# A change to a kernel

A Trainium2 kernel in raw Bass. Each change is traced through the code before it is run; then its result is given, and at the end why.

## The inputs

From the reference program:

~~~python
D_MODEL = 1024
BATCH = 1
SEQ = 1024
DEPTH = 2
EXPAND = 2
MIX_WIDTH = EXPAND * D_MODEL
HG_WIDTH = MIX_WIDTH // 2
HG_HEAD_DIM = 128
HG_HEADS = HG_WIDTH // HG_HEAD_DIM
HG_CHUNK = 64
ATT_WIDTH = MIX_WIDTH - HG_WIDTH
ATT_HEAD_DIM = 64
ATT_HEADS = ATT_WIDTH // ATT_HEAD_DIM
ATT_KV_HEADS = max(1, ATT_HEADS // 8)
ATT_GROUP = ATT_HEADS // ATT_KV_HEADS
KV_WIDTH = ATT_KV_HEADS * ATT_HEAD_DIM
WINDOW = 128
ATT_BLOCK = 128
ATT_SCALE = 1.0 / math.sqrt(ATT_HEAD_DIM)
ROPE_THETA = 10000.0
NORM_EPS = 1e-6
NEG_INF = -1e30
LB_FLOOR = 1e-20
SPLIT_SIZES = (HG_WIDTH, HG_WIDTH, HG_WIDTH, HG_WIDTH, ATT_WIDTH, KV_WIDTH, KV_WIDTH, ATT_WIDTH)
IN_WIDTH = int(sum(SPLIT_SIZES))
SPLIT_POINTS = tuple(int(v) for v in np.cumsum(SPLIT_SIZES)[:-1])
MIX_WIDTH_2 = D_MODEL
FOURIER_WIDTH = MIX_WIDTH_2 // 2
ATTN_WIDTH = MIX_WIDTH_2 - FOURIER_WIDTH
N_FOURIER_GROUPS = 4
FOURIER_GROUP_DIM = FOURIER_WIDTH // N_FOURIER_GROUPS
N_ATTN_HEADS = 4
ROT_DIM = HEAD_DIM // 4
def setup_inputs(seed=0):
    out = dict(first_inputs(seed))
    for name, value in second_inputs(seed + 1).items():
        if name != "x":
            out[name + "_2"] = value
    return out
def setup_inputs(seed=0):
    import zlib
    import numpy as np
    out = dict(_drawn_inputs(seed))
    spreads = {}
    factors = {'lb_param': 7.05,
     'sinks': 5.858,
     'norm_gain_2': 4.693,
     'q_norm_gain_2': 8.0,
     'k_norm_gain_2': 8.0,
     'lambda_q1_2': 8.0,
     'lambda_q2_2': 2.694,
     'lambda_k2_2': 6.113,
     'subln_gain_2': 8.0}
    for name, (base, spread) in spreads.items():
        noise = np.random.default_rng([zlib.crc32(name.encode()), seed]).standard_normal(out[name].shape)
        drawn = base * np.exp(spread * noise) if base else spread * noise
        out[name] = jnp.asarray(drawn.astype(out[name].dtype))
    for name, factor in factors.items():
        out[name] = (out[name] * factor).astype(out[name].dtype)
    return out
~~~

## The kernel

This version passes the check below. Parts that the changes do not touch are left out, as marked.

~~~python
import math
from contextlib import ExitStack
import numpy as np
import concourse.bass as bass
import concourse.mybir as mybir
F32 = mybir.dt.float32
F32R = mybir.dt.float32r
I32 = mybir.dt.int32
ACT = mybir.ActivationFunctionType
ALU = mybir.AluOpType
AX_X = mybir.AxisListType.X
P = 128
D = 1024
DT = D // P
S = 1024
ST = S // P
META = 16
T2 = S + META
DEPTH = 2
EPS = 1e-6
LB_FLOOR = 1e-20
HEADS = 8
E_IN = 6400
COL_Q, COL_F, COL_I, COL_Z = 0, 1024, 2048, 3072
COL_QA, COL_KA, COL_VA, COL_ZA = 4096, 5120, 5248, 5376
MIX = 2048
CT = MIX // P
PAIRS = 8
# ... lines 29 to 32 left out
C_ID, C_ONES, C_BLK, C_CD, C_SD = [128 * i for i in range(5)]
# ... lines 34 to 55 left out
    half = 32
# ... lines 57 to 79 left out
    def link(instruction):
        count.n += 1
        instruction.then_inc(count.sem, 1)
        eng.wait_ge(count.sem, count.value)
    return link
SEMS_A = """const_in lvl_in par_in par_ready lb_diff lb_exp ch_used steps
xt_in0 xt_in1 xt_in2 xt_in3 xt_in4 xt_in5 xt_in6 xt_in7 std_ready h_ready tr_ready hi_ready lo_ready
# ... lines 87 to 103 stand in the diff
GROUPS = 4
HEADS2 = 4
HD2 = 64
CH2 = [(0, 348), (348, 346), (694, 346)]
NK2 = [(i * P, min(P, T2 - i * P)) for i in range(9)]
NF = T2 // 2 + 1
# ... lines 110 to 112 left out
CT2 = D // P
W_O2 = (3 * P, 3 * P, 2 * P + META)
SEMS_B = """b_lv_in b_wf_in b_metat_ready b_lsum_ready b_lexp_ready b_par_in b_xt_in b_std_ready b_h_ready b_tr_ready b_hi_ready b_lo_ready b_meta_ready
# ... lines 116 to 122 stand in the diff
I_F2 = 6 * GROUPS
LOG_EXP = "natural_log_exp_and_others"
PRO2 = "k0 k1 k2 q0 sk q1 q2 v0 sq v1 v2 vt g0 g1 g2"
STEPS2 = [[("k0", ""), ("k1", ""), ("k2", ""), ("sk", "q0"), ("q1", "q2"), ("sq", ""), ("w0", ""), ("", ""), ("w1", "")],
          [("v2", ""), ("k0", ""), ("vt k1", "k2"), ("sk", "q0"), ("q1", "q2"), ("sq", "g0"), ("g1", ""), ("g2", ""), ("w0", "")],
# ... lines 128 to 131 left out
def items2(text, own, other):
    items = []
    for name in text.split():
        kind, ch = (name, range(3)) if name in ("sk", "sq", "vt") else (name[0], [int(name[1])])
# ... lines 136 to 152 left out
I_B = I_F2 + len(ORDER2)
# ... lines 154 to 170 left out
def build(nc, x, w_in, w_out, g_pre, g_post, lb_param, g_head, sinks, meta, norm_gain2, w_in2, w_fourier, q_gain2, k_gain2,
          lambda_q1, lambda_k1, lambda_q2, lambda_k2, subln_gain, w_out2, consts, lvl_mask, rope_tab, lam_tab, rope2_tab, dft, out):
    ctx = ExitStack()
    with ctx:
        def sb(name, shape, dt=F32, scope=ctx):
            return scope.enter_context(nc.sbuf_tensor(name, shape, dt))
# ... lines 177 to 219 left out
        with ExitStack() as sA:
# ... lines 221 to 235 left out
            with ExitStack() as s2:
                catA = sb("catA", [P, PAIRS, S], F32, s2)
                with ExitStack() as s3:
                    KD = sb("KD", [P, 2, S], F32, s3)
                    VT = sb("VT", [P, ST, P], F32, s3)
                    QR = sb("QR", [P, 2, S], F32, s3)
                    RQ = sb("RQ", [P, S], F32, s3)
                    ropet = sb("ropet", [P, 2, S], F32, s3)
# ... lines 244 to 249 stand in the diff
                    XT2 = sb("XT2", [P, 2, D], F32, s4)
                    Y0 = sb("Y0", [P, ST, 512], F32, s4)
# ... lines 252 to 254 left out
        with ExitStack() as sB:
            GB = sb("GB", [P, 2, T2], F32, sB)
            KM = sb("KM", [P, 2, 2, T2], F32R, sB)
# ... lines 258 to 268 left out
                wfs = sb("wfs", [P, GROUPS, P], F32, s7)
                mtmp = sb("mtmp", [P, DT, META], F32, s7)
# ... lines 271 to 277 stand in the diff
                RT = sb("RT", [P, T2], F32, s8)
                rope2 = sb("rope2", [P, 2, T2], F32, s8)
                SP = sb("SP", [P, 2, 2, T2], F32, s8)
                A2T = sb("A2T", [P, 9, 3 * P], F32, s8)
                sqo = sb("sqo", [P, 3 * P], F32, s8)
# ... lines 283 to 289 left out
        psum = [banks[:, i, :] for i in range(8)]
# ... lines 291 to 295 left out
        def cc(col, n=P):
            return cst[:, col:col + n]
# ... lines 298 to 305 left out
        def apart(eng):
            eng.sem_inc(g("steps"), 1)
# ... lines 308 to 314 left out
        def _(sp):
            sp.dma_start(cst[:, :], consts).then_inc(g("const_in"), 16)
            sp.dma_start(xres[META:T2, :], x[0]).then_inc(g("const_in"), 16)
            sp.dma_start(xres[0:META, :], meta).then_inc(g("const_in"), 16)
            with nc.allow_non_contiguous_dma(reason="a few short parameter vectors"):
# ... lines 320 to 325 left out
                for c, gain in enumerate((q_gain2, k_gain2)):
                    for half in range(2):
                        sp.dma_start(qk_all[half * HD2:(half + 1) * HD2, :, c], gain.rearrange("l p -> p l")).then_inc(g("b_par_in"), 16)
# ... lines 329 to 331 left out
            def load(e, slot, L, col):
                sp.wait_ge(g("w_split"), e + 1)
                sp.dma_start(raw[:, slot, :].rearrange("p (t e) -> p t e", t=DT),
                             wi[bass.ds(L, 1), :, :, bass.ds(col, P)].rearrange("l p t e -> p (l t) e")).then_inc(g(f"w_in{slot}"), 16)
            with sp.Fori(0, DEPTH) as L:
                with sp.Fori(0, HEADS) as h:
                    for j, col in enumerate((COL_F, COL_Q, COL_I, COL_Z)):
                        load(L * W_A + h * 4 + j, j % 2, L, h * P + col)
                e0 = 4 * HEADS
                load(L * W_A + e0, 0, L, COL_KA)
# ... lines 342 to 366 stand in the diff
                        for j in range(2):
                            sp.wait_ge(g("w_split"), L * W_A + e0 + CT * dh + t * 2 + j + 1)
# ... lines 369 to 372 left out
            def load2(e, slot, L, col):
                sp.wait_ge(g("w_split"), DEPTH * W_A + e + 1)
                sp.dma_start(raw[:, slot, :].rearrange("p (t e) -> p t e", t=DT),
                             wi2[:, bass.ds(L, 1), :, bass.ds(col, P)].rearrange("p l t e -> p (l t) e")).then_inc(g(f"w_in{slot}"), 16)
            with sp.Fori(0, DEPTH) as L:
# ... lines 378 to 384 left out
                def out_in(n):
                    sp.wait_ge(g("w_split"), DEPTH * W_A + L * W_B + 2 * GROUPS + 4 * HEADS2 + n + 1)
                    sp.dma_start(raw[:, n % 2, :], wo2[bass.ds(L, 1), n, :, :].rearrange("l p e -> p (l e)")).then_inc(g(f"w_in{n % 2}"), 16)
                def rotate2(kind, h):
                    m = "qk".index(kind)
                    sp.wait_ge(g("qn_ready"), L * 2 * HEADS2 + 2 * h + 2 - m)
                    for base in (0, HD2):
                        for r in (0, 8):
                            sp.dma_start(RT[base + r:base + r + 8, :], QN[base + 8 - r:base + 16 - r, m, :]).then_inc(g("rb_in"), 16)
                def stack_keys(h):
                    sp.wait_ge(g("klo_ready"), L * HEADS2 + h + 1)
                    for c in range(2):
                        sp.dma_start(KM[HD2 - HD2 * c:2 * HD2 - HD2 * c, h % 2, c, :].bitcast(F32), QN[HD2 * c:HD2 * c + HD2, 1, :]).then_inc(g("kd2_in"), 16)
# ... lines 398 to 453 left out
        def _(pool):
# ... lines 455 to 468 left out
            def split_in(e, slot, used):
                if used is not None:
                    pool.wait_ge(g("proj_ready"), used)
                split(e, slot, whi[:, slot, :, :].rearrange("p t e -> p (t e)"), wlo[:, slot, :, :].rearrange("p t e -> p (t e)"), raw[:, slot, :])
            end_phase(pool, phase, "ph_pool")
            with pool.Fori(0, DEPTH) as L:
                o_own = own.enter(L, "pool_A")
                o_ph = phase.enter(L, "phases_A")
                i0 = L * I_A
# ... lines 478 to 524 left out
                e0 = 4 * HEADS
                split_in(L * WP_A + e0 // 2, 0, i0 + I_HEAD - 2)
                split_in(L * WP_A + e0 // 2, 1, i0 + I_HEAD)
                split_in(L * WP_A + e0 // 2 + 1, 0, i0 + I_HEAD + 2)
# ... lines 529 to 545 stand in the diff
                WL = H[:, 1, 0:CT * 512].rearrange("p (t e) -> p t e", t=CT)
                def out_weights(e, t, j):
                    split(e, j, WH[:, bass.ds(t, 1), :].rearrange("p t e -> p (t e)"),
                          WL[:, bass.ds(t, 1), :].rearrange("p t e -> p (t e)"), raw[:, j, 0:512])
                e0 = L * WP_A + e0 // 2
# ... lines 551 to 582 left out
            with pool.Fori(0, DEPTH) as L:
                o_own = own.enter(L, "pool_B")
                o_ph = phase.enter(L, "phases_B")
                i0 = L * I_B + DEPTH * I_A
# ... lines 587 to 655 left out
        def _(pe):
# ... lines 657 to 660 left out
            with pe.Fori(0, DEPTH) as L:
                o_ph = phase.enter(L, "phases_A")
                i0 = L * I_A
# ... lines 664 to 675 left out
                def project(e, slot, item, half, k0=0, k1=DT, bk=None):
                    if k0 == 0:
                        pe.wait_ge(g("w_split"), L * W_A + e + 3)
                        pe.wait_ge(g("proj_free"), i0 + item + 1)
                    for k in range(k0, k1):
                        a = k * T2 + 512 * half
                        for n, (w, part) in enumerate(((whi, 0), (whi, 1), (wlo, 0))):
                            last = nc.tensor.matmul(bank(half if bk is None else bk), w[:, slot, k, :], H[:, part, a:a + 512],
                                                    start=k == 0 and n == 0, stop=k == DT - 1 and n == 2)
                    if k1 == DT:
                        last.then_inc(g("proj_ready"), 1)
# ... lines 687 to 719 left out
                def head_sum(hh, half):
                    pe.wait_ge(g("sq_ready"), hh * 2 + half + 1)
                    nc.tensor.matmul(bank(7), cc(C_ONES), sqh[:, :], start=True, stop=True).then_inc(g("sum_ready"), 1)
# ... lines 723 to 730 left out
                e0 = 4 * HEADS
                it = I_HEAD
# ... lines 733 to 736 left out
                for half in range(2):
                    pe.wait_ge(g("proj_free"), i0 + I_HEAD + 3 + 3)
                    pe.wait_ge(g("proj_free"), i0 + it + 1)
                    for s in range(4):
                        last = nc.tensor.transpose(psum[half][:, s * P:s * P + P], QR[:, 1, (half * 4 + s) * P:(half * 4 + s) * P + P], ident)
# ... lines 742 to 754 stand in the diff
                        last = nc.tensor.matmul(psum[2 + 2 * (n % 2) + hp][:, 256 - (n + 1) * P + k0:256],
                                                QR[r, p % 2, n * P:n * P + P], KD[r, p // 4, k0:n * P + P], start=True, stop=True)
                    last.then_inc(g("sc_ready"), 1)
                def transposes(t):
                    m = t % 8
                    pe.wait_ge(g("p_ready"), L * PAIRS * 8 + t + 1)
                    pe.wait_ge(g("pt_ready"), L * PAIRS * 8 + t + 2)
# ... lines 762 to 765 left out
                    last.then_inc(g("prt_ready"), 1)
                def values(t):
                    p, m = divmod(t, 8)
                    kv = p // 4
                    pe.wait_ge(g("pt_ready"), L * PAIRS * 8 + t + 3)
                    if m % 4 == 0:
                        pe.wait_ge(g("cata_ready"), (L * PAIRS + p) * 2 + m // 4 + 2)
# ... lines 773 to 777 left out
                    if m % 4 == 3:
                        last.then_inc(g("oa_ready"), 1)
                pe.wait_ge(g("kd_in"), L * 64 + 64)
                for t in range(PAIRS * 8 + 2):
# ... lines 782 to 793 stand in the diff
                fence(pe, phase, "ph_pe")
                e0 += 2 + 2 * PAIRS
                for t in range(CT):
                    pe.wait_ge(g("w_split"), L * W_A + e0 + t + 3)
# ... lines 798 to 806 left out
                for s in range(ST):
                    pe.wait_ge(g("y0_ready"), L * ST + s + 1)
                    for t in range(CT):
# ... lines 810 to 812 left out
                        if s == 0:
                            pe.wait_ge(g("w_split"), L * W_A + e0 + CT + t + 3)
# ... lines 815 to 822 left out
            with pe.Fori(0, DEPTH) as L:
                o_ph = phase.enter(L, "phases_B")
                i0 = L * I_B + DEPTH * I_A
# ... lines 826 to 893 left out
                def third(e, slot, ch, bk):
                    pe.wait_ge(g("w_split"), L * W_B + DEPTH * W_A + e + 3)
# ... lines 896 to 901 left out
                def item(kind, h, ch):
                    n = ITEM2[(kind, h, ch)]
                    bk = psum[n % 2]
                    pe.wait_ge(g("proj_free"), i0 + n + 1)
# ... lines 906 to 908 left out
                    elif kind == "vt":
                        pe.wait_ge(g("proj_free"), i0 + ITEM2[("v", h, 2)] + 1 + 2)
# ... lines 911 to 913 left out
                    elif kind == "o":
                        pe.wait_ge(g("sqo_ready"), (L * HEADS2 + h) * 3 + ch + 1)
                        w = W_O2[ch]
                        last = nc.tensor.matmul(bk[:, 0:w], cc(C_ONES), sqo[:, 0:w], start=True, stop=True)
                    else:
                        a, w = CH2[ch]
                        pe.wait_ge(g("sq2_ready"), L * 2 * HEADS2 + 2 * h + 1 + (kind == "sq"))
                        last = nc.tensor.matmul(bk[:, 0:w], cc(C_BLK), SQ[:, a:a + w], start=True, stop=True)
                    last.then_inc(g("proj_ready"), 1)
                def scores2(t, k):
                    h, i = divmod(t, NB2)
# ... lines 925 to 937 stand in the diff
                    for n, tiles in enumerate(((0, 1, 2, 3), (4, 5, 6, 7), (8,))):
                        pe.wait_ge(g("t_free"), (L * NS2 + t) * 3 + n + 1)
                        if nq < P:
                            apart(pe)
                        for at, k in enumerate(tiles):
                            a, m = NK2[k]
                            last = nc.tensor.transpose(psum[5 + (3 * t + n) % 2][0:m, at * P:at * P + nq], SP[0:nq, t % 2, 0, a:a + m], ident[0:nq, 0:nq])
                        last.then_inc(g("t_ready"), 1)
                def values2(h, T):
                    pe.wait_ge(g("t_free"), (L * NS2 + h * NB2 + 3 * T + 3) * 3 + 2)
# ... lines 948 to 955 stand in the diff
                for t in range(NS2 + 2):
                    h, i = divmod(t, NB2)
# ... lines 958 to 984 left out
                pe.wait_ge(g("w_split"), DEPTH * W_A + L * W_B + W_B + 2)
# ... lines 986 to 1000 left out
        def _(act):
# ... lines 1002 to 1010 left out
            with act.Fori(0, DEPTH) as L:
                o_own = own.enter(L, "act_A")
                o_ph = phase.enter(L, "phases_A")
                i0 = L * I_A
# ... lines 1015 to 1034 left out
                def evac(item, bk, *steps):
                    act.wait_ge(g("proj_ready"), i0 + item + 1)
                    for out, func, scale in steps:
                        last = nc.scalar.activation(out, bank(bk), func, scale=scale)
                    last.then_inc(g("proj_free"), 1)
# ... lines 1040 to 1046 left out
                def head_log(h, par):
                    act.wait_ge(g("proj_free"), i0 + h * 8 + 2 + 2)
                    nc.scalar.activation(BB[:, par, :], BB[:, par, :], ACT.Ln, scale=lnscale[:, bass.ds(h, 1)],
                                         bias=lnbias[:, bass.ds(h, 1)]).then_inc(g("lnf_ready"), 1)
# ... lines 1051 to 1102 left out
                act.dma_start(ropet[:, :, :], rope_tab).then_inc(g("rope_in"), 16)
                it = I_HEAD
                halves = [slice(0, 512), slice(512, 1024)]
                for n in range(4):
                    evac(it + n, n % 2, (QR[:, n // 2, halves[n % 2]], ACT.Copy, 1.0))
                it += 4
# ... lines 1109 to 1119 stand in the diff
                        m = (t - 2) % 8
                        act.wait_ge(g("prt_ready"), L * PAIRS * 8 + t - 1)
                        a = P if m == 0 else 0
                        for hp in range(2):
                            last = nc.scalar.copy(PT[:, m % 2, 2 * hp:2 * hp + 2, :].rearrange("p a b -> p (a b)")[:, a:2 * P],
# ... lines 1125 to 1133 stand in the diff
                        st = stt[:, n % 2, :]
                        for hp in range(2):
# ... lines 1136 to 1145 stand in the diff
                def high(u):
                    if 2 <= u <= CT:
                        act.wait_ge(g("ch_used"), L * USES + u - 1)
                    elif u > CT and u % 2 == 0:
# ... lines 1150 to 1152 left out
                    dst = CHI[:, u % 2, :, :]
                    nc.scalar.copy(dst.rearrange("p t s -> p (t s)") if u < CT else dst, part_of(u)).then_inc(g("ch_ready"), 1)
# ... lines 1155 to 1180 left out
            with act.Fori(0, DEPTH) as L:
                o_own = own.enter(L, "act_B")
                o_ph = phase.enter(L, "phases_B")
                i0 = L * I_B + DEPTH * I_A
# ... lines 1185 to 1234 left out
                for gr in range(GROUPS):
# ... lines 1236 to 1246 left out
                    if gr < GROUPS - 1:
                        if gr:
                            act.wait_ge(g("cat_out"), (L * (CT2 - 1) + gr) * 16)
# ... lines 1250 to 1256 left out
                def take(kind, h, ch):
# ... lines 1258 to 1262 left out
                    if kind == "k" and ch == 0 and h:
                        act.wait_ge(g("kd2_in"), hn * 32)
                    if kind == "g" and ch == 0:
                        if h:
                            act.wait_ge(g("gate_ready"), hn)
# ... lines 1268 to 1273 stand in the diff
                            evac2(n, n % 2, VK[0:META, 8, :], P, p=META)
                    elif kind == "o":
                        w = W_O2[ch]
                        evac2(n, n % 2, rso[:, 0:w], w, ACT.Ln, 1.0 / P, eps[:, :])
                        act.wait_ge(g("proj_free"), i0 + n + 1 + 2)
                        nc.scalar.activation(rso[:, 0:w], rso[:, 0:w], ACT.Exp, scale=-0.5).then_inc(g("rso_ready"), 1)
# ... lines 1280 to 1283 left out
                    if ch == 2 and kind in ("sk", "sq"):
                        act.wait_ge(g("proj_free"), i0 + n + 1 + 2)
                        act.wait_ge(g("rp_ready"), 2 * hn + (kind == "sq"))
                        link(nc.scalar.activation(RT[:, :], SQ[:, :], ACT.Ln))
                        nc.scalar.activation(RT[:, :], RT[:, :], ACT.Exp, scale=-0.5).then_inc(g("rx_ready"), 1)
                    if ch == 2 and kind in ("k", "q"):
                        act.wait_ge(g("qn_ready"), 2 * hn + (kind == "q"))
                        act.wait_ge(g("proj_free"), i0 + n + 1 + 2)
                        nc.scalar.activation(SQ[:, :], QN[:, "qk".index(kind), :], ACT.Square).then_inc(g("sq2_ready"), 1)
                def gate_silu(h):
                    act.wait_ge(g("proj_free"), i0 + ITEM2[("g", h, 2)] + 1 + 2)
                    nc.scalar.activation(GB[:, 1, :], GB[:, 1, :], ACT.Silu).then_inc(g("z2_ready"), 1)
                    nc.scalar.preload_act_table_set(LOG_EXP)
                def high_keys(h):
                    act.wait_ge(g("rp_ready"), L * 2 * HEADS2 + 2 * h + 1)
                    if h >= 2:
                        act.wait_ge(g("s_ready"), (L * NS2 + (h - 1) * NB2) * 6)
# ... lines 1301 to 1321 left out
                for t in range(NS2 + 2):
# ... lines 1323 to 1336 left out
                    if 0 < t <= NS2:
                        b = (t - 1) % NB2
                        q0, nq = b % 3 * P, NK2[b][1]
# ... lines 1340 to 1347 left out
                    if t < NS2:
                        nq = NK2[i][1]
# ... lines 1350 to 1383 left out
        def _(dve):
# ... lines 1385 to 1405 left out
            with dve.Fori(0, DEPTH) as L:
                o_own = own.enter(L, "dve_A")
                o_ph = phase.enter(L, "phases_A")
                i0 = L * I_A
# ... lines 1410 to 1481 left out
                def head(h, par, nxt):
                    hh = L * HEADS + h
                    for c in range(NSLOT):
                        q = (c + 1) // 2 + 1
                        beside, late = [], c % 2 == 0
                        if q < 4 or nxt:
                            beside = weighted(hh * 4 + q, par if q < 4 else 1 - par, q % 4, late)
# ... lines 1489 to 1513 left out
                head(HEADS - 2, 0, True)
                head(HEADS - 1, 1, False)
# ... lines 1516 to 1532 stand in the diff
                        gated(p - 1, 1)
                    st, sp_ = stt[:, n % 2, :], stt[:, 1 - n % 2, :]
                    w = slice(P, 2 * P) if n == 0 else slice(0, 2 * P)
                    nw = P if n == 0 else 2 * P
                    wp = slice(P, 2 * P) if n == 1 else slice(0, 2 * P)
                    sk = sink[:, 2 * (p % PAIRS):2 * (p % PAIRS) + 2]
                    sm = SM[:, n % 2, :, w]
                    if t < PAIRS * 8:
                        mask = cst[:, C_MASK:C_MASK + 256][:, w].rearrange("p (o k) -> p o k", o=1).to_broadcast([P, 2, nw])
                        dve.wait_ge(g("sc_ready"), t0 + 1)
                        V.tensor_tensor(sm, banks[:, 2 + 2 * (n % 2):4 + 2 * (n % 2), w], mask, ALU.add).then_inc(g("sm_ready"), 1)
                    if t:
                        dve.wait_ge(g("ex_ready"), t0)
                        summed = mark(V.tensor_tensor(sp_[:, 8:10], sp_[:, 6:8], sp_[:, 4:6], ALU.add))
                    if t < PAIRS * 8:
                        dve.wait_ge(g("sm_ready"), t0 + 3)
# ... lines 1549 to 1555 left out
                    if t:
                        until(inverse)
                        for hp in range(2):
                            last = V.tensor_scalar(SM[:, 1 - n % 2, hp, wp], SM[:, 1 - n % 2, hp, wp], sp_[:, 10 + hp:11 + hp], None, ALU.mult)
                        last.then_inc(g("p_ready"), 1)
                    if t < PAIRS * 8:
# ... lines 1562 to 1567 stand in the diff
                def low(u):
                    dve.wait_ge(g("ch_ready"), L * 2 * CT + u + 1)
                    shape = (lambda ap: ap.rearrange("p t s -> p (t s)")) if u < CT else (lambda ap: ap)
                    V.tensor_tensor(shape(CLO[:, u % 2, :, :]), part_of(u), shape(CHI[:, u % 2, :, :]).bitcast(F32), ALU.subtract).then_inc(g("cl_ready"), 1)
                def finish(s):
# ... lines 1573 to 1579 left out
                    V.tensor_tensor(XT2[:, s % 2, 512:D], bank(s), XT2[:, s % 2, 512:D], ALU.add).then_inc(g("xo_ready"), 1)
# ... lines 1581 to 1590 left out
            with dve.Fori(0, DEPTH) as L:
                o_own = own.enter(L, "dve_B")
                o_ph = phase.enter(L, "phases_B")
                i0 = L * I_B + DEPTH * I_A
# ... lines 1595 to 1629 left out
                for m in range(2):
                    dve.wait_ge(g("tabh_ready"), L * 2 + m + 1)
                    V.tensor_tensor(TL[:, m, :], stage[:, :], TH[:, m, :].bitcast(F32), ALU.subtract).then_inc(g("tabl_ready"), 1)
# ... lines 1633 to 1637 left out
                def fold(gr):
                    dve.wait_ge(g("proj_free"), i0 + 6 * gr + 3 + 2)
# ... lines 1640 to 1643 left out
                for gr in range(GROUPS):
                    fold(gr)
                    for k, (j, n) in enumerate(((0, 2), (2, 2), (4, 1))):
                        dve.wait_ge(g("uh_ready"), (L * GROUPS + gr) * 3 + k + 1)
                        V.tensor_tensor(UL[:, j:j + n, :, :].rearrange("p j m e -> p (j m e)"), psum[4 + k][0:JP, 0:n * 2 * P],
                                        UH[:, j:j + n, :, :].rearrange("p j m e -> p (j m e)").bitcast(F32), ALU.subtract).then_inc(g("ul_ready"), 1)
# ... lines 1650 to 1653 left out
                    for f, (a, n) in enumerate(FCH):
                        last = V.tensor_tensor(QS[:, a:a + n], psum[4 + f][:, 0:n], QS[:, a:a + n], ALU.add)
                    link(last)
                    V.tensor_tensor(GB[:, gr % 2, 0:NF], GB[:, gr % 2, 0:NF], PM[:, 0:NF], ALU.mult)
                    V.tensor_tensor(GB[:, gr % 2, NF:T2], GB[:, gr % 2, NF:T2], QS[:, NF - 2:0:-1], ALU.mult).then_inc(g("fcat_ready"), 1)
                end_phase(dve, phase, "ph_dve")
# ... lines 1660 to 1665 stand in the diff
                    link(V.scalar_tensor_tensor(SQ[:, :], SQ[:, :], -0.5, RT[:, :], ALU.mult, ALU.mult))
                    link(V.tensor_tensor(SQ[:, :], SQ[:, :], RT[:, :], ALU.mult))
                    link(V.scalar_tensor_tensor(SQ[:, :], SQ[:, :], 1.5, RT[:, :], ALU.add, ALU.mult))
                    V.scalar_tensor_tensor(QN[:, m, :], QN[:, m, :], qkg[:, m:m + 1], SQ[:, :], ALU.mult, ALU.mult).then_inc(g("qn_ready"), 1)
                def roped2(kind):
# ... lines 1671 to 1674 left out
                    V.tensor_tensor(QN[:, m, :], QN[:, m, :], RT[:, :], ALU.add).then_inc(g("rp_ready"), 1)
                def low_keys(h):
                    dve.wait_ge(g("khi_ready"), L * HEADS2 + h + 1)
                    for c in range(2):
                        r = slice(HD2 * c, HD2 * c + HD2)
                        last = V.tensor_tensor(QN[r, 1, :].bitcast(F32R), QN[r, 1, :], KM[r, h % 2, c, :].bitcast(F32), ALU.subtract)
                    last.then_inc(g("klo_ready"), 1)
                def low_queries(h, part):
                    dve.wait_ge(g("qhi_ready"), L * 2 * HEADS2 + 2 * h + part + 1)
# ... lines 1684 to 1690 stand in the diff
                    j, c = divmod(k, 2)
                    a, n = CH2[j]
                    dve.wait_ge(g("s_ready"), (L * NS2 + t) * 6 + k + 1)
                    V.tensor_scalar(SP[0:nq, t % 2, c, a:a + n], psum[2 + k % 3][0:nq, 0:n], 1.0, None, ALU.mult, ALU.max,
                                    accum_out=st2[0:nq, t % 2, 3 * c + j:3 * c + j + 1]).then_inc(g("s_free"), 1)
                def combine(t):
                    nq = NK2[t % NB2][1]
                    st = st2[0:nq, t % 2, :]
                    dve.wait_ge(g("e_ready"), L * NS2 + t + 1)
# ... lines 1700 to 1702 left out
                    V.scalar_tensor_tensor(SP[0:nq, t % 2, 0, :], SP[0:nq, t % 2, 1, :], st[:, 14:15], SP[0:nq, t % 2, 0, :], ALU.mult, ALU.add).then_inc(g("pr_ready"), 1)
                def output(h, T):
                    w = W_O2[T]
                    dve.wait_ge(g("rso_ready"), (L * HEADS2 + h) * 3 + T + 1)
                    dve.wait_ge(g("cat_out"), (L * (CT2 - 1) + GROUPS + h) * 16)
                    V.scalar_tensor_tensor(GB[:, 0, 3 * P * T:3 * P * T + w], psum[7][:, 0:w], subg[:, :], rso[:, 0:w], ALU.mult, ALU.mult).then_inc(g("o2_free"), 1)
                    if T == 2:
                        dve.wait_ge(g("z2_ready"), L * HEADS2 + h + 1)
                        dve.wait_ge(g("o2_free"), (L * HEADS2 + h) * 3 + T + 2)
                        V.tensor_tensor(GB[:, 0, :], GB[:, 0, :], GB[:, 1, :], ALU.mult).then_inc(g("gate_ready"), 1)
# ... lines 1713 to 1719 left out
                for t in range(NS2 + 1):
# ... lines 1721 to 1731 left out
                    if t < NS2:
                        for k in range(3, 6):
                            evacuate(t, k)
                        nq = NK2[i][1]
# ... lines 1736 to 1738 left out
                        V.tensor_scalar(st[:, 8:10], st[:, 6:8], -1.0, None, ALU.mult).then_inc(g("m_ready"), 1)
# ... lines 1740 to 1788 left out
~~~

## The check

Each version is built for the chip and then run in the instruction-level simulator with its race detector on. The run must end, and the outputs must be finite and agree with the reference within bounds. A version can fail by a data race, a semaphore race, a deadlock, NaN or inf, wrong values, a read of memory that it has not written, or a refusal by the build. The simulator fills memory that was never written with NaN and refuses most reads of bytes that still belong to an earlier tile.

## Change 1, to the kernel above

~~~diff
--- before.py
+++ after.py
@@ -87,17 +87,26 @@
 w_in0 w_in1 w_split proj_ready proj_free
 lnf_ready bb_ready dd_ready ee_ready kx_ready sd_ready at_ready ki_ready u_ready st_ready
 o_ready sq_ready sum_ready rs_ready
-rope_in rot_in kd_in ropek_ready qr_ready sc_ready sm_ready nm_ready ex_ready p_ready prt_ready pt_ready oa_ready cata_ready
+rope_in rot_in kd_in ropek_ready qr_ready ze_ready zr_ready zs_ready sc_ready sm_ready nm_ready ex_ready p_ready prt_ready pt_ready oa_ready cata_ready
 ch_ready cl_ready y_ready y0_ready stdy_ready xo_ready x_in0 x_in1 x_out gp_in
 ph_act ph_dve ph_pool ph_pe act_chain dve_chain pool_chain""".split()
-TURNS = {"act_A": 48, "act_h": 4, "dve_A": 797, "dve_h": 128, "pool_A": 90, "pool_h": 8, "pool_w": 2, "phases_A": 4,
+TURNS = {"act_A": 48, "act_h": 4, "dve_A": 797, "dve_h": 128, "pool_A": 98, "pool_h": 8, "pool_w": 2, "phases_A": 4,
          "act_B": 18, "dve_B": 187, "pool_B": 38, "pool_w2": 2, "phases_B": 4}
 W_A = 4 * HEADS + 2 + 2 * PAIRS + 2 * CT
 WP_A = W_A // 2
 I_HEAD = 8 * HEADS
 I_PAIR0 = I_HEAD + 4 + 2
 I_A = I_PAIR0 + 4 * PAIRS
-ROTS = PAIRS + 1
+ROTS2 = 64 + 128 * PAIRS
+def pair_items(p):
+    if p < 0:
+        return [("q", 0, 0), ("q", 0, 1)]
+    if p < PAIRS - 1:
+        return [("q", p + 1, 0), ("z", p, 0), ("q", p + 1, 1), ("z", p, 1)]
+    return [("z", p, 0), ("z", p, 1)]
+PAIR_ORDER = [item for p in range(-1, PAIRS) for item in pair_items(p)]
+PAIR_ITEM = {item: I_PAIR0 + n for n, item in enumerate(PAIR_ORDER)}
+assert len(PAIR_ORDER) == I_A - I_PAIR0
 USES = CT - 1 + ST
 E2 = 3072
 COL_F2, COL_Q2, COL_K2, COL_V2, COL_G2 = 0, 512, 1024, 1536, 2048
@@ -116,7 +125,7 @@
 tab_in tabh_ready tabl_ready aw_ready awc_ready
 fold_ready u1_ready uh_ready ul_ready pq_ready qs_ready fcat_ready
 b_rope_in sq2_ready rx_ready qn_ready rb_in rp_ready khi_ready klo_ready kd2_in qhi_ready qlo_ready qd2_in qe2_in
-s_ready s_free m_ready e_ready pr_ready t_ready t_free o2_ready sqo_ready rso_ready o2_free gate_ready z2_ready cat_out cb_in0 cb_in1
+s_ready s_free m_ready e_ready pr_ready t_ready t_free o2_ready sqo_ready rso_ready o2_free gate_ready z2_ready pad_ready cat_out cb_in0 cb_in1
 bch_ready bcl_ready by_ready bxo_ready bx_in0 bx_in1 bx_out""".split()
 W_B = 2 * GROUPS + 4 * HEADS2 + CT2
 WP_B = W_B // 2
@@ -244,6 +253,7 @@
                     SM = sb("SM", [P, 2, 2, 256], F32, s3)
                     PT = sb("PT", [P, 2, 4, P], F32, s3)
                     stt = sb("stt", [P, 2, 16], F32, s3)
+                    EZ = sb("EZ", [P, S], F32, s3)
                 with ExitStack() as s4:
                     CHI = sb("CHI", [P, 2, 8, P], F32R, s4)
                     CLO = sb("CLO", [P, 2, 8, P], F32R, s4)
@@ -271,7 +281,7 @@
             with ExitStack() as s8:
                 QN = sb("QN", [P, 2, T2], F32, s8)
                 QH = sb("QH", [P, 2, T2], F32R, s8)
-                QLO = sb("QLO", [P, T2], F32R, s8)
+                QL = sb("QL", [P, 2, T2], F32R, s8)
                 VT2 = sb("VT2", [P, T2], F32, s8)
                 VK = sb("VK", [P, 9, P], F32, s8)
                 SQ = sb("SQ", [P, T2], F32, s8)
@@ -342,25 +352,31 @@
                 load(L * W_A + e0 + 1, 1, L, COL_VA)
                 load(L * W_A + e0 + 2, 0, L, COL_QA)
                 load(L * W_A + e0 + 3, 1, L, COL_ZA)
-                def rotate(src):
+                def rotate(src, dst):
                     for b in range(4):
-                        sp.dma_start(RQ[32 * b:32 * b + 32, :], src[32 * (b ^ 1):32 * (b ^ 1) + 32, :]).then_inc(g("rot_in"), 16)
+                        sp.dma_start(dst[32 * b:32 * b + 32], src[32 * (b ^ 1):32 * (b ^ 1) + 32]).then_inc(g("rot_in"), 16)
+                def rotate_queries(p, half):
+                    sp.wait_ge(g("proj_free"), i0 + PAIR_ITEM[("q", p, half)] + 1 + 2)
+                    if p:
+                        sp.wait_ge(g("qr_ready"), (L * PAIRS + p) * 2 + half - 1)
+                    t = slice(512 * half, 512 * half + 512)
+                    rotate(QR[:, p % 2, t], RQ[:, t])
                 i0 = L * I_A
                 sp.wait_ge(g("proj_free"), i0 + I_HEAD + 2 + 2)
-                rotate(QR[:, 0, :])
+                rotate(QR[:, 0, :], RQ[:, :])
                 sp.wait_ge(g("ropek_ready"), L + 1)
                 for kv in range(2):
                     for h in range(2):
                         sp.dma_start(KD[64 * h:64 * h + 64, kv, :], QR[64 * kv:64 * kv + 64, 0, :]).then_inc(g("kd_in"), 16)
-                for p in range(PAIRS):
-                    if p < PAIRS - 1:
-                        load(L * W_A + e0 + 4 + p * 2, 0, L, (p + 1) * P + COL_QA)
-                    sp.wait_ge(g("proj_free"), i0 + I_PAIR0 + p * 4 + 2 + 2)
-                    if p:
-                        sp.wait_ge(g("qr_ready"), L * PAIRS + p)
-                    rotate(QR[:, p % 2, :])
-                    if p < PAIRS - 1:
-                        load(L * W_A + e0 + 5 + p * 2, 1, L, (p + 1) * P + COL_ZA)
+                load(L * W_A + e0 + 4, 0, L, P + COL_QA)
+                for half in range(2):
+                    rotate_queries(0, half)
+                for p in range(PAIRS - 1):
+                    load(L * W_A + e0 + 5 + p * 2, 1, L, (p + 1) * P + COL_ZA)
+                    rotate_queries(p + 1, 0)
+                    if p < PAIRS - 2:
+                        load(L * W_A + e0 + 6 + p * 2, 0, L, (p + 2) * P + COL_QA)
+                    rotate_queries(p + 1, 1)
                 e0 += 2 + 2 * PAIRS
                 for dh in range(2):
                     with sp.Fori(0, CT // 2) as t:
@@ -529,17 +545,33 @@
                 split_in(L * WP_A + e0 // 2 + 1, 1, i0 + I_HEAD + 4)
                 fence(pool, phase, "ph_pool")
                 pool.wait_ge(g("rope_in"), L * 16 + 16)
+                def roped(p, half):
+                    t = slice(512 * half, 512 * half + 512)
+                    pool.wait_ge(g("rot_in"), L * ROTS2 + 64 + (2 * p + half + 1) * 64)
+                    apart(pool)
+                    nc.gpsimd.tensor_tensor(QR[:, p % 2, t], QR[:, p % 2, t], ropet[:, 0, t], ALU.mult)
+                    link(nc.gpsimd.tensor_tensor(RQ[:, t], RQ[:, t], ropet[:, 1, t], ALU.mult))
+                    nc.gpsimd.tensor_tensor(QR[:, p % 2, t], QR[:, p % 2, t], RQ[:, t], ALU.add).then_inc(g("qr_ready"), 1)
+                def silu(p, half):
+                    t = slice(512 * half, 512 * half + 512)
+                    pool.wait_ge(g("zr_ready"), (L * PAIRS + p) * 2 + half + 1)
+                    apart(pool)
+                    nc.gpsimd.tensor_tensor(catA[:, p, t], catA[:, p, t], EZ[:, t], ALU.mult).then_inc(g("zs_ready"), 1)
+                split_in(L * WP_A + e0 // 2 + 2, 0, i0 + PAIR_ITEM[("q", 0, 1)] + 1)
+                for half in range(2):
+                    roped(0, half)
                 for p in range(PAIRS):
-                    par = p % 2
+                    if p:
+                        silu(p - 1, 1)
                     if p < PAIRS - 1:
-                        split_in(L * WP_A + e0 // 2 + 2 + p, 0, i0 + I_PAIR0 + p * 4 + 2)
-                    pool.wait_ge(g("rot_in"), (L * ROTS + p + 2) * 64)
-                    apart(pool)
-                    nc.gpsimd.tensor_tensor(QR[:, par, :], QR[:, par, :], ropet[:, 0, :], ALU.mult)
-                    link(nc.gpsimd.tensor_tensor(RQ[:, :], RQ[:, :], ropet[:, 1, :], ALU.mult))
-                    nc.gpsimd.tensor_tensor(QR[:, par, :], QR[:, par, :], RQ[:, :], ALU.add).then_inc(g("qr_ready"), 1)
+                        roped(p + 1, 0)
+                    silu(p, 0)
+                    if p < PAIRS - 2:
+                        split_in(L * WP_A + e0 // 2 + 3 + p, 0, i0 + PAIR_ITEM[("q", p + 1, 1)] + 1)
                     if p < PAIRS - 1:
-                        split_in(L * WP_A + e0 // 2 + 2 + p, 1, i0 + I_PAIR0 + p * 4 + 4)
+                        roped(p + 1, 1)
+                        split_in(L * WP_A + e0 // 2 + 2 + p, 1, i0 + PAIR_ITEM[("z", p, 1)] + 1)
+                silu(PAIRS - 1, 1)
                 pool.wait_ge(g("proj_ready"), i0 + I_A)
                 e0 += 2 + 2 * PAIRS
                 WH = H[:, 0, 0:CT * 512].rearrange("p (t e) -> p t e", t=CT)
@@ -742,13 +774,24 @@
                     last.then_inc(g("proj_ready"), 1)
                     it += 1
                 assert it == I_PAIR0
-                for n in range(4):
-                    project(e0 + 2 + n // 2, n // 2, it + n, n % 2)
+                def pair_project(item, k0, k1):
+                    kind, p, half = item
+                    it = PAIR_ITEM[item]
+                    project(e0 + 2 + 2 * p + (kind == "z"), int(kind == "z"), it, half, k0, k1, it % 2)
+                for item in pair_items(-1):
+                    pair_project(item, 0, DT)
+                def beside(p, n, part):
+                    if p < PAIRS - 1:
+                        k0 = 4 * (n % 2) + 2 * part
+                        pair_project(pair_items(p)[n // 2], k0, k0 + 2)
+                    elif p < PAIRS:
+                        k0 = 2 * (n % 4) + part
+                        pair_project(pair_items(p)[n // 4], k0, k0 + 1)
                 def scores(t):
                     p, n = divmod(t, 8)
                     pe.wait_ge(g("sm_ready"), L * PAIRS * 8 + t + 1)
-                    if n == 0:
-                        pe.wait_ge(g("qr_ready"), L * PAIRS + p + 1)
+                    if n % 4 == 0:
+                        pe.wait_ge(g("qr_ready"), (L * PAIRS + p) * 2 + n // 4 + 1)
                     k0 = max(n - 1, 0) * P
                     for hp in range(2):
                         r = slice(64 * hp, 64 * hp + 64)
@@ -782,12 +825,10 @@
                     p, n = divmod(t, 8)
                     if t < PAIRS * 8:
                         scores(t)
-                    if p < PAIRS - 1:
-                        project(e0 + 4 + p * 2 + n // 4, n // 4, I_PAIR0 + (p + 1) * 4 + n // 2, n // 2 % 2, 4 * (n % 2), 4 * (n % 2) + 2)
+                    beside(p, n, 0)
                     if t >= 2:
                         values(t - 2)
-                    if p < PAIRS - 1:
-                        project(e0 + 4 + p * 2 + n // 4, n // 4, I_PAIR0 + (p + 1) * 4 + n // 2, n // 2 % 2, 4 * (n % 2) + 2, 4 * (n % 2) + 4)
+                    beside(p, n, 1)
                     if 1 <= t <= PAIRS * 8:
                         transposes(t - 1)
                 end_phase(pe, phase, "ph_pe")
@@ -925,13 +966,12 @@
                     j, c = divmod(k, 2)
                     q0, nq = NK2[i]
                     a, n = CH2[j]
-                    r = slice(HD2 * c, HD2 * c + HD2)
                     pe.wait_ge(g("s_free"), (L * NS2 + t) * 6 + k + 1)
                     if nq < P:
                         apart(pe)
                     bk = psum[2 + k % 3][0:nq, 0:n]
                     nc.tensor.matmul(bk, QH[:, c, q0:q0 + nq], KM[:, h % 2, c, a:a + n], start=True, stop=False)
-                    nc.tensor.matmul(bk, QLO[r, q0:q0 + nq], KM[r, h % 2, c, a:a + n], start=False, stop=True).then_inc(g("s_ready"), 1)
+                    nc.tensor.matmul(bk, QL[:, c, q0:q0 + nq], KM[:, h % 2, c, a:a + n], start=False, stop=True).then_inc(g("s_ready"), 1)
                 def transposes2(t):
                     q0, nq = NK2[t % NB2]
                     pe.wait_ge(g("pr_ready"), L * NS2 + t + 1)
@@ -948,8 +988,7 @@
                     pe.wait_ge(g("o2_free"), (L * HEADS2 + h) * 3 + T + 1)
                     w = W_O2[T]
                     for k in range(9):
-                        n = NK2[k][1]
-                        last = nc.tensor.matmul(psum[7][:, 0:w], VK[0:n, k, :], A2T[0:n, k, 0:w], start=k == 0, stop=k == 8)
+                        last = nc.tensor.matmul(psum[7][:, 0:w], VK[:, k, :], A2T[:, k, 0:w], start=k == 0, stop=k == 8)
                     last.then_inc(g("o2_ready"), 1)
                 for it in items2(PRO2, 0, 0):
                     item(*it)
@@ -1109,11 +1148,21 @@
                 for n in range(2):
                     evac(it, n, (VT[:, 4 * n:4 * n + 4, :].rearrange("p a b -> p (a b)"), ACT.Copy, 1.0))
                     it += 1
-                def pair_item(p, n):
-                    evac(I_PAIR0 + p * 4 + n, n % 2, (QR[:, p % 2, halves[n % 2]] if n < 2 else catA[:, p, halves[n % 2]], ACT.Copy, 0.125 if n < 2 else 1.0))
+                def pair_item(item):
+                    kind, p, half = item
+                    it = PAIR_ITEM[item]
+                    t = halves[half]
+                    if kind == "q":
+                        evac(it, it % 2, (QR[:, p % 2, t], ACT.Copy, 0.125))
+                    else:
+                        if p:
+                            act.wait_ge(g("zs_ready"), (L * PAIRS + p) * 2 + half - 1)
+                        evac(it, it % 2, (EZ[:, t], ACT.Exp, -1.0), (catA[:, p, t], ACT.Copy, 1.0))
+                        act.wait_ge(g("proj_free"), i0 + it + 1 + 2)
+                        nc.scalar.activation(EZ[:, t], EZ[:, t], ACT.Identity, bias=cc(C_ONES, 1)).then_inc(g("ze_ready"), 1)
                 act.wait_ge(g("kd_in"), L * 64 + 64)
-                for n in range(4):
-                    pair_item(0, n)
+                for item in pair_items(-1):
+                    pair_item(item)
                 for t in range(PAIRS * 8 + 2):
                     p, n = divmod(t, 8)
                     if t >= 2:
@@ -1125,9 +1174,13 @@
                                                   psum[6][:, hp * 2 * P + a:hp * 2 * P + 2 * P])
                         last.then_inc(g("pt_ready"), 1)
                     if n % 2 == 0 and n and p < PAIRS - 1:
-                        pair_item(p + 1, n // 2 - 1)
+                        pair_item(pair_items(p)[n // 2 - 1])
                     if n == 0 and 0 < p < PAIRS:
-                        pair_item(p, 3)
+                        pair_item(pair_items(p - 1)[3])
+                    if p >= PAIRS - 1 and t == PAIRS * 8 - 4:
+                        pair_item(("z", PAIRS - 1, 0))
+                    if t == PAIRS * 8:
+                        pair_item(("z", PAIRS - 1, 1))
                     if t < PAIRS * 8:
                         w = slice(P, 2 * P) if n == 0 else slice(0, 2 * P)
                         act.wait_ge(g("nm_ready"), L * PAIRS * 8 + t + 1)
@@ -1136,10 +1189,6 @@
                             nc.scalar.activation(SM[:, n % 2, hp, w], SM[:, n % 2, hp, w], ACT.Exp, bias=st[:, 2 + hp:3 + hp],
                                                  accum_out=st[:, 6 + hp:7 + hp])
                         nc.scalar.activation(st[:, 4:6], st[:, 4:6], ACT.Exp).then_inc(g("ex_ready"), 1)
-                        if n == 1:
-                            act.wait_ge(g("proj_free"), i0 + I_PAIR0 + p * 4 + 4 + 2)
-                            nc.scalar.activation(catA[:, p, :], catA[:, p, :], ACT.Silu)
-                            nc.scalar.preload_act_table_set(LOG_EXP)
                 end_phase(act, phase, "ph_act")
                 fence(act, phase, "ph_act")
                 act.dma_start(gpost[:, :], g_post[bass.ds(L, 1), :].to_broadcast([P, D])).then_inc(g("gp_in"), 16)
@@ -1268,6 +1317,8 @@
                         else:
                             act.wait_ge(g("cat_out"), (L * (CT2 - 1) + GROUPS) * 16)
                     if kind == "vt":
+                        if h == 0 and ch == 2:
+                            act.wait_ge(g("pad_ready"), L + 1)
                         if ch < 2:
                             evac2(n, n % 2, VK[:, 4 * ch:4 * ch + 4, :].rearrange("p a b -> p (a b)"), 512)
                         else:
@@ -1516,17 +1567,26 @@
                 end_phase(dve, phase, "ph_dve")
                 fence(dve, phase, "ph_dve")
                 dve.wait_ge(g("rope_in"), L * 16 + 16)
-                dve.wait_ge(g("rot_in"), L * ROTS * 64 + 64)
+                dve.wait_ge(g("rot_in"), L * ROTS2 + 64)
                 V.tensor_tensor(QR[:, 0, :], QR[:, 0, :], ropet[:, 0, :], ALU.mult)
                 link(V.tensor_tensor(RQ[:, :], RQ[:, :], ropet[:, 1, :], ALU.mult))
                 V.tensor_tensor(QR[:, 0, :], QR[:, 0, :], RQ[:, :], ALU.add).then_inc(g("ropek_ready"), 1)
                 def gated(p, half):
                     dve.wait_ge(g("oa_ready"), (L * PAIRS + p) * 2 + half + 1)
+                    dve.wait_ge(g("zs_ready"), (L * PAIRS + p) * 2 + half + 1)
                     z = catA[:, p, 512 * half:512 * half + 512]
                     V.tensor_tensor(z, bank(7), z, ALU.mult).then_inc(g("cata_ready"), 1)
+                def inverse_gate(p, half):
+                    z = EZ[:, 512 * half:512 * half + 512]
+                    dve.wait_ge(g("ze_ready"), (L * PAIRS + p) * 2 + half + 1)
+                    V.reciprocal(z, z).then_inc(g("zr_ready"), 1)
                 for t in range(PAIRS * 8 + 1):
                     p, n = divmod(t, 8)
                     t0 = L * PAIRS * 8 + t
+                    if n == 5:
+                        inverse_gate(p, 0)
+                    if n == 1 and p:
+                        inverse_gate(p - 1, 1)
                     if n == 6:
                         gated(p, 0)
                     if n == 2 and p:
@@ -1562,6 +1622,7 @@
                         until(highest)
                         V.tensor_tensor(st[:, 4:6], sk, st[:, 0:2], ALU.subtract)
                         V.tensor_scalar(st[:, 2:4], st[:, 0:2], -1.0, None, ALU.mult).then_inc(g("nm_ready"), 1)
+                inverse_gate(PAIRS - 1, 1)
                 gated(PAIRS - 1, 1)
                 end_phase(dve, phase, "ph_dve")
                 fence(dve, phase, "ph_dve")
@@ -1660,6 +1721,10 @@
                 fence(dve, phase, "ph_dve")
                 dve.wait_ge(g("b_rope_in"), L * 16 + 16)
                 apart(dve)
+                for c in range(2):
+                    V.memset(QL[HD2 - HD2 * c:2 * HD2 - HD2 * c, c, :].bitcast(F32), 0.0)
+                V.memset(VK[:, 8, :], 0.0)
+                V.memset(A2T[:, 8, :], 0.0).then_inc(g("pad_ready"), 1)
                 def normed2(kind, h):
                     m = "qk".index(kind)
                     dve.wait_ge(g("rx_ready"), L * 2 * HEADS2 + 2 * h + 2 - m)
@@ -1684,7 +1749,7 @@
                     t = slice(S, T2) if part else slice(0, S)
                     for c in range(2):
                         r = slice(HD2 * c, HD2 * c + HD2)
-                        last = V.tensor_tensor(QLO[r, t], QN[r, 0, t], QH[r, c, t].bitcast(F32), ALU.subtract)
+                        last = V.tensor_tensor(QL[r, c, t], QN[r, 0, t], QH[r, c, t].bitcast(F32), ALU.subtract)
                     last.then_inc(g("qlo_ready"), 1)
                 def evacuate(t, k):
                     nq = NK2[t % NB2][1]
~~~

### Trace

1. Hunks in order.
- Semaphores: adds `ze_ready`, `zr_ready`, `zs_ready` and `pad_ready`. `ROTS` becomes `ROTS2` = 64 + 128·8 = 1088. Adds `PAIR_ORDER` and `PAIR_ITEM`.
- SBUF: adds `EZ` [128,1024] F32. `QLO` becomes `QL` with two planes.
- SP: rotations by half into `RQ`, `rot_in`; the loads into `raw` slots 0 and 1 are placed anew among them.
- Pool: `roped(p, half)`, `silu(p, half)`, new split order, `w_split`.
- PE: `pair_project` and `beside` on banks 0 and 1; `scores` waits per half; `scores2` and `values2` use full partitions.
- Act: `pair_item` makes exp, copy and add-one; the Silu and its preload go; the `vt` item waits for `pad_ready`.
- DVE: `inverse_gate`, `gated` also waits for `zs_ready`; pad memsets; `QL` write.

2. Item order. `pair_items(-1)` gives 2 items, p = 0..6 give 28, p = 7 gives 2, so 32 = 4·8 and the assert holds. `I_PAIR0` = 64 + 6 = 70, even, so `it % 2` alternates banks 0, 1 on both PE and Act. At p = 0, `beside` at n = 0 and 1 covers k = 0–1, 2–3, 4–5, 6–7 of one item. At p = 7 it covers `2 * (n % 4) + part`, k = 0..7, for z(7,0) at n = 0..3 and z(7,1) at n = 4..7. Act takes them at t = 60 and t = 64. `project` waits for `i0 + item + 1`, the evacuation two items back. This closes.

3. Gate chain. Act writes `EZ[:, t]` by Exp, then the copy increments `proj_free`; the Identity waits for `i0 + it + 1 + 2`, then raises `ze_ready`. DVE waits for `ze_ready` and raises `zr_ready`; Pool multiplies and raises `zs_ready`. Can z(1,0) overwrite `EZ` early? Its wait is 2 + 0 − 1 = 1, which is `silu(0, 0)`. z(1,1) waits for 2, which is `silu(0, 1)`. Pool's order is (0,0), (0,1), (1,0) and so on, 16 per layer. The catA product is read in `gated` after the matching `zs_ready`. Closed by those counts.

4. Rotation writes. `rotate_queries(p, half)` writes `RQ[:, t]`. For p = 1, half 0, it waits for `qr_ready` ≥ 2 + 0 − 1 = 1, which is `roped(0, 0)`; half 1 waits for 2. For p = 0, SP has already passed `ropek_ready`. So the bytes of `RQ` are free when rewritten.

5. Rotation counts. Each `rotate` issues four DMAs of 16 on one semaphore, 64 in all. In layer 0 the keys bring `rot_in` to 64, and DVE consumes that before `ropek_ready`. Then SP runs:
`for half in range(2): rotate_queries(0, half)`.
Half 0 waits for `proj_free` of q(0,0) and issues four DMAs. Half 1 waits for `proj_free` of q(0,1) and issues four more. For p = 0 the `if p:` wait is skipped. Does anything make half 1 follow the landing of half 0, or Pool's consumption of it? `proj_free` comes from Act, whose q(0,1) evacuation does not look at `rot_in`, and SP waits on nothing else.

6. The consumer is `pool.wait_ge(g("rot_in"), L * ROTS2 + 64 + (2 * p + half + 1) * 64)`, which is 128 for `roped(0, 0)` and 192 for `roped(0, 1)`. With eight DMAs in flight on one semaphore, 128 can be reached by, say, 48 from half 0 and 16 from half 1. The Trainium skill's DMA page states that completion is not FIFO per issuing engine, and that two DMAs in flight sharing a semaphore let a wait pass before the earlier one has fully landed. The order of issue on SP therefore does not close this.

7. Was it so in the old code? There `rotate` for pair p > 0 waited for `qr_ready` ≥ L·8 + p, all of `roped` for p − 1, so only one group of four was outstanding, and every wait equalled the sum of everything issued. That property is gone. A middle trip shows it too: `rotate_queries(1, 0)` waits only for `qr_ready` ≥ 1, so it may be issued while half 1 of pair 0 is still landing, and the wait for 192 can be met by its increments. The wait at 128 can thus be met by different increments.

8. Split order. Take E = 32 in layer 0, with a baseline of 2 on `w_split` as the constants `e + 1` and `e + 3` imply. Splits of KA, VA, QA0, ZA0 reach E + 6. Pool then does QA1 (E + 7), then at p = 0 QA2 (E + 8), then ZA1 (E + 9). SP loads in the order QA1, ZA1, QA2, ZA2. ZA2 is e = E + 7, and waits for `w_split` ≥ E + 8. Is ZA1 already out of `raw[:, 1, :]` then? E + 8 is reached by the split of QA2. Pool's ZA1 split comes later, after `roped(1, 1)` and after z(1's predecessor) z(0,1) is projected. SP's other waits on the way, `proj_free` for q(1,1) and `qr_ready` ≥ 2, do not cover that split.

9. So the DMA of ZA2 may overwrite raw slot 1 before or during Pool's read of ZA1: a data race. On PE the new order does no harm: q(2,0) waits for E + 9, after QA2 and ZA1, and z(1,·) follows on the same queue. z(7,0) waits for E + 20, the last split. No cycle appears.

10. Second phase. `QL` halves outside r are zeroed by DVE on its own queue, disjoint from the halves `low_queries` writes; PE reads after `qlo_ready`, raised by DVE later. `VK[:, 8, :]` and `A2T[:, 8, :]` are memset first, Act overwrites VK after `pad_ready`, and the remaining rows hold zeros, so the 128-row products add nothing. `EZ` adds 4 KiB per partition in scope s3; the total cannot be formed from the printed lines.

11. Numbers. z is copied, multiplied by 1/(1 + exp(−z)), which is silu. Bias `cc(C_ONES, 1)` is a [128,1] pointer. Overflow would need −z above about 88; nothing printed suggests it.

12. Ranking. Two faults stand. The shared `rot_in` with two halves outstanding is met at pair 0, before any score. The early reload of raw slot 1 is met only when ZA2 is loaded, one pair later. Neither is closed by a printed wait. The forecast is a semaphore race on `rot_in` first, with the data race on `raw` as the nearest alternative.

Verdict before the run: it fails with a semaphore race (chance of passing: 4 in 100).

### Result

The version failed with a semaphore race.

~~~text
SemaphoreRace: Pool (I-2536) waits for semaphore $141 rot_in >= 128, which can be met by SP (I-237) (incremented it to 80), SP (I-238) (incremented it to 96), SP (I-239) (incremented it to 112), SP (I-240) (incremented it to 128) and also by SP (I-239) (incremented it to 112), SP (I-240) (incremented it to 128), SP (I-246) (incremented it to 144), SP (I-247) (incremented it to 160): on hardware the wait may pass after either.
~~~

## Trying a fix

Steps 5 and 6 found it: Pool's `rot_in` >= 128 (I-2536) can count SP I-246 and I-247 instead of I-237 and I-238. In this fix each group is issued after the previous one has landed. The separate `raw` slot 1 fault of steps 8 and 9 is mended too.

~~~diff
--- before.py
+++ after.py
@@ -360,4 +360,5 @@
                     if p:
                         sp.wait_ge(g("qr_ready"), (L * PAIRS + p) * 2 + half - 1)
+                    sp.wait_ge(g("rot_in"), L * ROTS2 + 64 + (2 * p + half) * 64)
                     t = slice(512 * half, 512 * half + 512)
                     rotate(QR[:, p % 2, t], RQ[:, t])
@@ -373,4 +374,5 @@
                     rotate_queries(0, half)
                 for p in range(PAIRS - 1):
+                    sp.wait_ge(g("w_split"), L * W_A + e0 + 5 + p * 2 + 2)
                     load(L * W_A + e0 + 5 + p * 2, 1, L, (p + 1) * P + COL_ZA)
                     rotate_queries(p + 1, 0)
~~~

SP now issues a rotation group only at the total of all earlier groups, so later increments follow the counted ones. The extra `w_split` wait makes ZA2 wait for E + 9, the split of ZA1, and likewise up to ZA7. Both waits look back to work that Pool reaches without the delayed DMA, so no cycle is expected. The remaining risk is a hidden fault, likely in left-out lines of `EZ` aliasing or the second phase. Chance of passing: 80 in 100.

The patched version passed the check.

The patched version passed in the simulator; it was not run on a chip. The `rot_in` fault is cured, with more order than the data need: the two halves' DMAs into disjoint halves of `RQ` no longer overlap. One semaphore per half would keep that overlap. At p = 0 the added `w_split` wait, E + 7, is also unneeded, since ZA0 has left slot 1 at E + 6. The counts E + 6 to E + 9 rest on the left-out lines of `split`, where `w_split` is raised, and on the baseline of 2 inferred in step 8. The text before the run says that both waits look back to work of Pool; the `rot_in` wait looks back to SP's own earlier DMAs. No run tested the `w_split` hunk alone.

## Why change 1 failed

A count that other increments can fill does not show that the ones meant have arrived. For a wait for at least a count, an increment that was not counted is safe if it is ordered after the wait or after the increments counted; half 1 of pair 0 was ordered after neither. The kernel before the change was protected by `qr_ready` ≥ `L * PAIRS + p` for the pairs after the first, and by `ropek_ready` for pair 0, which then had a single group.

A chip could be harmed: the DMA page of the Trainium skill reports stale partitions when DMAs in flight share a semaphore, so Pool could read bytes of `RQ` that the rotation has not yet written.

The trace in hindsight. Steps 5 to 7 decided it.

Step 8, "Is ZA1 already out": Pool's ZA1 split is E + 9, so SP's E + 8 does not cover it; this stands. Step 9, "On PE the new order does no harm", stands too: z(1,0) has e = E + 5 and its own wait is only E + 8, which QA2 meets before ZA1 at E + 9, but q(2,0) comes before it on the PE queue and waits for E + 9. The patched version removes the early reload: the load of ZA2 waits for E + 9. Neither run settles that fault: the failing run stopped at `rot_in`, and no run had the `rot_in` repair without the `w_split` wait.

To carry over. When a DMA group on one semaphore is split into halves, check at every trip, the first included, whether a wait's count can be filled by increments that are ordered neither after that wait nor after the increments it counts; when the consumer's order of splits changes, recount every wait on its counter.
